# A change to a kernel

A Trainium2 kernel in raw Bass. Each change is traced through the code before it is run; then its result is given, and at the end why.

## The inputs

From the reference program:

~~~python
D_MODEL = 1024
BATCH = 1
SEQ = 512
DEPTH = 2
DEC_BATCH = 1
DEC_SEQ = 32
PAST_LEN = 1024
CHUNK = 64
N_MIXERS = 2
N_SB_LAYERS = (DEPTH + N_MIXERS - 1) // N_MIXERS
N_RW_LAYERS = DEPTH // N_MIXERS
SB_HEADS = 16
SB_HEAD_DIM = D_MODEL // SB_HEADS
Q_BLOCK = 128
RW_HEAD_DIM = 64
RW_HEADS = D_MODEL // RW_HEAD_DIM
RW_DECAY_LORA = max(32, int(round(1.8 * D_MODEL ** 0.5 / 32)) * 32)
RW_AAA_LORA = max(32, int(round(1.8 * D_MODEL ** 0.5 / 32)) * 32)
RW_MV_LORA = max(32, int(round(1.3 * D_MODEL ** 0.5 / 32)) * 32)
RW_GATE_LORA = max(32, int(round(0.6 * D_MODEL ** 0.8 / 32)) * 32)
RW_GN_EPS = 64e-5
N_MEM = 256
XA_HEADS = 4
XA_HEAD_DIM = D_MODEL // XA_HEADS
FFN_HIDDEN = ((8 * D_MODEL // 3 + 255) // 256) * 256
NORM_EPS = 1e-6
kernel_name = 'hybrid_stickbreak_rwkv7_stream'
~~~

The reference program's inputs, by name, type and shape:

~~~text
x_prompt: float32 [1, 512, 1024]
x_sample: float32 [1, 32, 1024]
mem_prompt: float32 [1, 256, 1024]
cache_sb_k: float32 [1, 1, 1024, 16, 64]
cache_sb_v: float32 [1, 1, 1024, 16, 64]
state_rwkv_wkv: float32 [1, 1, 16, 64, 64]
state_rwkv_shift: float32 [1, 1, 1024]
cache_mem_k: float32 [2, 1, 256, 4, 256]
cache_mem_v: float32 [2, 1, 256, 4, 256]
norm_mix: float32 [2, 1024]
norm_xattn: float32 [2, 1024]
norm_ffn: float32 [2, 1024]
norm_mem: float32 [2, 1024]
norm_final: float32 [1024]
sb_w_qkv: float32 [1, 1024, 3072]
sb_w_o: float32 [1, 1024, 1024]
rw_mu: float32 [1, 6, 1024]
rw_w_r: float32 [1, 1024, 1024]
rw_w_k: float32 [1, 1024, 1024]
rw_w_v: float32 [1, 1024, 1024]
rw_w_o: float32 [1, 1024, 1024]
rw_w0: float32 [1, 1024]
rw_w1: float32 [1, 1024, 64]
rw_w2: float32 [1, 64, 1024]
rw_a0: float32 [1, 1024]
rw_a1: float32 [1, 1024, 64]
rw_a2: float32 [1, 64, 1024]
rw_v0: float32 [0, 1024]
rw_v1: float32 [0, 1024, 32]
rw_v2: float32 [0, 32, 1024]
rw_g1: float32 [1, 1024, 160]
rw_g2: float32 [1, 160, 1024]
rw_k_k: float32 [1, 1024]
rw_k_a: float32 [1, 1024]
rw_r_k: float32 [1, 16, 64]
rw_lnx_w: float32 [1, 1024]
rw_lnx_b: float32 [1, 1024]
xa_w_q: float32 [2, 1024, 1024]
xa_w_kv: float32 [2, 1024, 2048]
xa_w_o: float32 [2, 1024, 1024]
ffn_w_gate_up: float32 [2, 1024, 5632]
ffn_w_down: float32 [2, 2816, 1024]
~~~

## The kernel

This version passes the check below. Parts that the changes do not touch are left out, as marked.

~~~python
from contextlib import ExitStack, contextmanager
import numpy as np
import concourse.bass as bass
from concourse import mybir
F32 = mybir.dt.float32
F32R = mybir.dt.float32r
I32 = mybir.dt.int32
BF16 = mybir.dt.bfloat16
ALU = mybir.AluOpType
ACT = mybir.ActivationFunctionType
AX_X = mybir.AxisListType.X
P = 128
D = 1024
KT = D // P
SEQ = 512
DEC = 32
T = SEQ + DEC
# ... lines 18 to 24 left out
FT = FF // P
DEPTH = 2
# ... lines 27 to 29 left out
REGION = KT * T
RING = 4
UNIT_KT = 8
# ... lines 33 to 37 left out
PRIMED = 1
# ... lines 39 to 54 left out
        self.base, self.splits, self.emptied = c.rounds, c.splits, list(c.emptied)
# ... lines 56 to 62 left out
def done(c, job, u, it=0):
    return c.unit_done[u % RING], it * job.rounds + (job.base + u // RING + 1)
def out_of(c, job, u, it=0):
# ... lines 66 to 73 left out
    def __init__(self, c, high, low, k=KT, t=T, high_at=0):
        self.high = c.region(high, k, t, high_at, F32R)
        self.full, self.low = c.region(low, k, t), c.region(low, k, t, dtype=F32R)
class Core:
    def __init__(self, nc, ctx, ins, outs):
# ... lines 79 to 83 left out
        self.high, self.high_r = self.aliased("weights_high", [P, 2, UNIT_KT, P])
# ... lines 85 to 92 left out
        self.slot_emptied = [nc.alloc_semaphore(f"slot_emptied{s}") for s in range(RING)]
# ... lines 94 to 96 left out
        self.emptied = [PRIMED] * RING
        self.jobs = []
# ... lines 99 to 122 left out
    def tile(self, name, shape, dtype=F32):
        return self.ctx.enter_context(self.nc.sbuf_tensor(name, shape, dtype))
# ... lines 125 to 128 left out
    def flat(self, r, n, at=0, dtype=F32):
        a = r * REGION + at
        if (a, n, dtype) not in self.views:
            name = f"words_{a}_{n}" + ("_r" if dtype == F32R else "")
            self.views[a, n, dtype] = self.nc.alloc_sbuf_tensor_at(name, [P, n], dtype, offset=self.base + 4 * a, align_bytes=4)
        return self.views[a, n, dtype][:]
def take_high(c, high, full):
    return c.nc.vector.tensor_scalar(high, full, 1.0, None, ALU.mult)
def take_low(c, low, full, high):
    return c.nc.vector.tensor_tensor(low, full, high.bitcast(F32), ALU.subtract)
# ... lines 139 to 155 left out
def multiply_unit(c, pe, job, it, u, x_ready=None, beside=None):
    nc, s, q = c.nc, u % RING, job.slot(u)
    w = job.tokens // 2 if job.tokens > 512 else job.tokens
    if job.parts:
        pe.wait_ge(c.weights_split[s], it * job.rounds + (job.splits + u // RING + 1))
    else:
        pe.wait_ge(c.weights_landed[s], it * (16 * job.rounds) + 16 * (job.base + u // RING + 1))
    if job.ready and u in job.ready:
        pe.wait_ge(*job.ready[u])
    if job.opens(u):
        pe.wait_ge(c.slot_emptied[q], it * len(job.closing(q)) + (job.emptied[q] + job.before(q, u)))
    if job.parts:
        high, low = c.high_r[:, s % 2], c.ring_r[:, s]
        x_high, x_low = job.parts(u)
        passes = [(high, x_high), (high, x_low), (low, x_high)]
    else:
        passes = [(c.ring[0:job.kp, s, :, 0:job.m(u)], job.moving(u))]
    n = job.kt(u)
    for k in range(n):
        if x_ready:
            pe.wait_ge(x_ready, k + 1)
        for h in range(job.tokens // w):
            for i, (weights, x) in enumerate(passes):
                last = nc.tensor.matmul(
                    c.psum[0:job.m(u), job.bank(q) + h, 0:w], weights[:, k, :], x[:, k, h * w:(h + 1) * w],
                    start=job.opens(u) and k == 0 and i == 0,
                    stop=job.closes(u) and k == n - 1 and i == len(passes) - 1)
        if beside:
            beside(k)
    last.then_inc(c.unit_done[s], 1)
def multiply_units(c, pe, job, norm=None):
# ... lines 187 to 191 left out
def split_unit(c, dve, job, it, u):
    s, n = u % RING, job.kt(u)
    full, low, high = c.ring[:, s, 0:n, :], c.ring_r[:, s, 0:n, :], c.high_r[:, s % 2, 0:n, :]
# ... lines 195 to 199 left out
    split = it * job.rounds + (job.splits + u // RING + 1)
# ... lines 201 to 228 left out
class Split:
    def __init__(self, c, name, full, high, low):
        self.c, self.full, self.high_part, self.low_part = c, full, high, low
        self.high, self.low = c.sem(name + "_high"), c.sem(name + "_low")
    def scalar(self, act):
        for k in range(KT):
            self.c.nc.scalar.activation(self.high_part[:, k, :], self.full[:, k, :], ACT.Copy).then_inc(self.high, 1)
    def vector(self, dve):
        for k in range(KT):
            dve.wait_ge(self.high, k + 1)
            take_low(self.c, self.low_part[:, k, :], self.full[:, k, :], self.high_part[:, k, :]).then_inc(self.low, 1)
# ... lines 240 to 248 left out
class Follow:
# ... lines 250 to 255 left out
        self.high, self.low = c.sem(name + "_high"), c.sem(name + "_low")
# ... lines 257 to 260 left out
        u, it = self.closing(k)
# ... lines 262 to 264 left out
    def scalar(self, act, k):
        nc = self.c.nc
        act.wait_ge(*out_of(self.c, self.job, *self.closing(k)))
        if self.high_part is not None:
            nc.scalar.activation(self.high_part[:, k, :], self.x[:, k, :], ACT.Identity, scale=self.gain[:, k:k + 1]).then_inc(self.high, 1)
        if k >= 3:
            act.wait_ge(self.totalled, k - 2)
        nc.scalar.activation(self.sq[k % 2] if k else self.total, self.x[:, k, :], ACT.Square).then_inc(self.squared, 1)
    def take_low(self, dve, k):
        dve.wait_ge(self.high, k + 1)
        self.c.nc.vector.scalar_tensor_tensor(out=self.low_part[:, k, :], in0=self.x[:, k, :], scalar=self.gain[:, k:k + 1],
                                              in1=self.high_part[:, k, :].bitcast(F32), op0=ALU.mult, op1=ALU.subtract).then_inc(self.low, 1)
# ... lines 277 to 282 left out
    def tensor(self, pe):
        c = self.c
        pe.wait_ge(self.totalled, KT - 1)
        for b in range(2):
            last = c.nc.tensor.matmul(c.psum[:, 6 + b, 0:HALF], c.ones[:], self.total[:, b * HALF:(b + 1) * HALF], start=True, stop=True)
        last.then_inc(self.summed, 1)
# ... lines 289 to 303 left out
        self.high, self.low = c.sem(name + "_high"), c.sem(name + "_low")
# ... lines 305 to 307 left out
    def scalar(self, act):
        nc = self.c.nc
        for k in range(KT + 1):
            if k < KT:
                if k >= 4:
                    act.wait_ge(self.summed, k - 3)
                nc.scalar.activation(self.sq[:, k % 4, :], self.x[:, k, :], ACT.Square).then_inc(self.squared, 1)
            if k >= 1:
                act.wait_ge(self.gained, k)
                nc.scalar.activation(self.parts.high[:, k - 1, :], self.parts.full[:, k - 1, :], ACT.Copy).then_inc(self.high, 1)
        act.wait_ge(self.meaned, 1)
        nc.scalar.activation(self.root, self.root, ACT.Sqrt).then_inc(self.rooted, 1)
    def tensor(self, pe):
        c = self.c
        for k in range(KT):
            pe.wait_ge(self.squared, k + 1)
            for b in range(self.nb):
                last = c.nc.tensor.matmul(c.psum[:, 6 + b, 0:self.w], c.ones[:], self.sq[:, k % 4, b * self.w:(b + 1) * self.w],
                                          start=k == 0, stop=k == KT - 1)
            last.then_inc(self.summed, 1)
    def vector(self, dve):
        for k in range(KT + 2):
            if k < KT:
                self.c.nc.vector.tensor_scalar(self.parts.full[:, k, :], self.x[:, k, :], self.gain[:, k:k + 1], None,
                                               ALU.mult).then_inc(self.gained, 1)
            j = k - 2
            if j >= 0:
                dve.wait_ge(self.high, j + 1)
                take_low(self.c, self.parts.low[:, j, :], self.parts.full[:, j, :], self.parts.high[:, j, :]).then_inc(self.low, 1)
# ... lines 337 to 345 left out
def project(c, job, nxt, by_vector, by_scalar, beside=None, norm=None, by_pool=None, starts=None):
# ... lines 347 to 394 left out
def scaled_to(c, dst, norm, scale=1.0):
# ... lines 396 to 493 left out
class Vectors:
    def __init__(self, c):
        self.c = c
        self.stack = [c.flat(5, P), c.flat(5, P, at=P)[0:56, :]]
        self.landed, self.turned, self.copied = c.nc.alloc_semaphore("vectors_landed"), c.sem("vectors_turned"), c.sem("vectors_copied")
        c.columns = c.tile("vector_columns", [P, P + 56])
        c.vec, self.loads = {}, []
        for t, rows, base in ((self.stack[0], ROWS_A, 0), (self.stack[1], ROWS_B, P)):
# ... lines 502 to 516 left out
    def copy(self, dve, bank):
        dve.wait_ge(self.turned, 1)
        self.c.nc.vector.tensor_copy(self.c.columns[:], self.c.psum[:, bank, 0:P + 56]).then_inc(self.copied, 1)
class Rows:
    def __init__(self, c, sources, stage, x, junk, stats, diag, inv, high, low):
# ... lines 522 to 524 left out
        self.landed = [c.nc.alloc_semaphore(f"x_rows_landed{m}") for m in range(len(sources))]
        self.turned, self.copied, self.high, self.low = (c.sem("x_" + n) for n in ("turned", "copied", "high", "low"))
# ... lines 527 to 545 left out
    def copy(self, dve, i):
        m, k = self.fills[i]
        w = self.sources[m].shape[0]
        dve.wait_ge(self.turned, i + 1)
        self.c.nc.vector.tensor_copy(self.x[:, k:k + 4, m * P:m * P + w],
                                     self.bank(i).rearrange("p (j t) -> p j t", j=4)[:, :, 0:w]).then_inc(self.copied, 1)
# ... lines 552 to 560 left out
    def take_low(self, dve, gain, k):
        dve.wait_ge(self.high, k + 1)
        self.c.nc.vector.scalar_tensor_tensor(out=self.low_part[:, k, :], in0=self.x[:, k, :], scalar=gain[:, k:k + 1],
                                              in1=self.high_part[:, k, :].bitcast(F32), op0=ALU.mult, op1=ALU.subtract).then_inc(self.low, 1)
# ... lines 565 to 595 left out
def project_qkv(c, job, nxt, x_rows, vectors, qkv, k_rows, v_rows, k_new, v_new, by_pool, past_loads, k_stored, v_stored):
# ... lines 597 to 606 left out
    with c.stage() as block:
# ... lines 608 to 667 left out
        def _(act):
# ... lines 669 to 677 left out
            for f in range(groups * tiles):
                g, i = divmod(f, tiles)
                cols = slice((g % 2) * 4 * P, (g % 2 + 1) * 4 * P)
                rows, new = (k_rows, k_new) if g < 2 else (v_rows, v_new)
# ... lines 682 to 695 left out
        self.k_landed, self.v_landed = ([c.nc.alloc_semaphore(f"past_{x}_landed{i}") for i in range(2)] for x in "kv")
# ... lines 697 to 702 left out
def stick_breaking(c, q, k, v_rows, v_new, past, o, spaces, v_stored):
    nc = c.nc
    spaces = [list(w) for w in spaces]
# ... lines 706 to 737 left out
    o_done, o_copied, so_done, so_copied = c.sem("o_done"), c.sem("o_copied"), c.sem("sample_o_done"), c.sem("sample_o_copied")
    with c.stage() as block:
# ... lines 740 to 938 left out
        def _(act):
# ... lines 940 to 955 left out
            def copy_out(p):
                act.wait_ge(o_done, p + 1)
                nc.scalar.copy(o[:, p, 0:SEQ], c.psum[:, 7, :]).then_inc(o_copied, 1)
            for p in range(PAIRS):
# ... lines 960 to 973 left out
                nc.scalar.copy(past_kt[:, 512:PAST], c.psum[:, 7, :]).then_inc(past_kt_hi, 1)
# ... lines 975 to 986 left out
                nc.scalar.activation(r_high, sps["s"][:, 0:PAIR_WORDS], ACT.Copy).then_inc(sp_high["s"], 1)
            weights_s(PAIRS - 1)
            copy_out(PAIRS - 1)
class Memory:
    def __init__(self, c, name, source, gain, rows, junk, stats, high, low):
        self.c, self.source, self.gain, self.rows, self.junk = c, source, gain, rows, junk
        self.total, self.root, self.inv = (stats[:, 2 * i:2 * i + 2] for i in range(3))
        self.high_part, self.low_part = high, low
        self.landed, self.squared, self.rooted, self.inverted, self.scaled, self.turned, self.high, self.low = (
            c.sem(name + x) for x in ("_landed", "_squared", "_rooted", "_inverted", "_scaled", "_turned", "_high", "_low"))
    def load(self, act):
        act.dma_start(self.rows, self.source.rearrange("(m p) d -> p m d", p=P)).then_inc(self.landed, 16)
    def normalise(self, act):
        nc = self.c.nc
        act.wait_ge(self.landed, 16)
        for m in range(NMEM // P):
            if m:
                act.wait_ge(self.squared, m)
            nc.scalar.activation(self.junk, self.rows[:, m, :], ACT.Square, accum_out=self.total[:, m:m + 1]).then_inc(self.squared, 1)
        act.wait_ge(self.squared, NMEM // P)
        nc.scalar.activation(self.root, self.total, ACT.Ln, scale=1.0 / D, bias=self.c.eps[:, 0:1]).then_inc(self.rooted, 1)
# ... lines 1008 to 1010 left out
        for m in range(NMEM // P):
            nc.scalar.activation(self.rows[:, m, :], self.rows[:, m, :], ACT.Identity, scale=self.inv[:, m:m + 1]).then_inc(self.scaled, 1)
    def tile(self, k):
        return self.c.psum[:, 6 + k // 2 % 2, (k % 2) * NMEM:(k % 2 + 1) * NMEM]
    def turn(self, pe, g):
        c = self.c
        pe.wait_ge(self.scaled, NMEM // P)
# ... lines 1018 to 1022 left out
        last.then_inc(self.turned, 1)
    def take_high(self, act, g):
        act.wait_ge(self.turned, g + 1)
        for k in (2 * g, 2 * g + 1):
            self.c.nc.scalar.activation(self.high_part[:, k, :], self.tile(k), ACT.Identity, scale=self.gain[:, k:k + 1]).then_inc(self.high, 1)
    def take_low(self, dve, g):
        dve.wait_ge(self.high, 2 * g + 2)
        for k in (2 * g, 2 * g + 1):
            self.c.nc.vector.scalar_tensor_tensor(out=self.low_part[:, k, :], in0=self.tile(k), scalar=self.gain[:, k:k + 1],
                                                  in1=self.high_part[:, k, :].bitcast(F32), op0=ALU.mult, op1=ALU.subtract).then_inc(self.low, 1)
def mix_and_query(c, name, layer, o, kv, xq, nxt, mem, norm, kv_out, kv_rows, q_out, cached, s_kt, stored, split=None):
# ... lines 1034 to 1039 left out
    with c.stage() as block:
# ... lines 1041 to 1046 left out
        def _(pe):
            def turn_rows(i):
                pe.wait_ge(*out_of(c, kv, 4 * i + 3))
# ... lines 1050 to 1087 left out
        def _(dve):
# ... lines 1089 to 1103 left out
            for u in range(xq.per):
                dve.wait_ge(*done(c, xq, u))
# ... lines 1106 to 1111 left out
                nc.vector.scalar_tensor_tensor(out=halves(q_out[:, u:u + 1, :]), in0=psum_of(c, xq, u), scalar=(D // XH) ** -0.5,
                                               in1=norm.inverse(), op0=ALU.mult, op1=ALU.mult).then_inc(c.slot_emptied[xq.slot(u)], 1)
            for u in range(kv.per - AHEAD):
                dve.wait_ge(*done(c, kv, u))
                split_unit(c, dve, kv, 0, u + AHEAD)
        @block.scalar
        def _(act):
            def copy_rows(i):
                for m in range(MT):
                    act.wait_ge(rows_turned, MT * i + m + 1)
                    nc.scalar.copy(kv_rows[:, m, 4 * i * P:4 * (i + 1) * P], c.psum[:, 6 + m, :]).then_inc(rows_copied, 1)
# ... lines 1123 to 1132 left out
            for s in range(RING):
                act.wait_ge(c.unit_done[s], xq.base)
            for src, rows in cached:
                act.dma_start(rows, src.rearrange("(m p) d -> p m d", p=P)).then_inc(cached_landed, 16)
            for g in range(4):
                act.wait_ge(cached_turned, g + 1)
                nc.scalar.copy(s_kt[:, 2 * g:2 * g + 2, :], c.psum[:, 6 + g % 2, :].rearrange("p (j n) -> p j n", j=2)).then_inc(cached_copied, 1)
            for u in range(kv.per):
                act.wait_ge(*done(c, kv, u))
                nc.scalar.copy(kv_out[:, u, :], psum_of(c, kv, u)).then_inc(c.slot_emptied[kv.slot(u)], 1)
                if u in (7, 11, 15):
                    copy_rows(u // 4 - 1)
            copy_rows(3)
            act.wait_ge(rows_copied, 4 * MT)
            for i, out in enumerate(("prompt_mem_k", "prompt_mem_v")):
                act.dma_start(c.outs[out][layer, 0].rearrange("(m p) h d -> p m (h d)", p=P), kv_rows[:, :, i * D:(i + 1) * D]).then_inc(stored, 16)
def cross_attention(c, name, q, kv, kv_rows, s_kt, s_v, o, scratch, rows_stored):
# ... lines 1150 to 1161 stand in the diff
            self.prob, self.prob_s = part(QT, NMEM), part(NMEM)[0:DEC, :]
            self.prob_t, self.prob_ts = part(MT, SEQ), part(MT, DEC)
            self.neg_max, self.total, self.inverse = part(QT + 1), part(QT + 1), part(QT + 1)
            bank = [c.psum[:, 4 * g + b, :] for b in range(4)]
            self.z = c.psum[:, 4 * g:4 * g + 2, :].rearrange("p b (i n) -> p (b i) n", i=2)
            self.wide = bank[0:2]
            self.z_s = bank[2][0:DEC, 0:NMEM]
# ... lines 1169 to 1180 stand in the diff
        @block.sync
        def _(sp):
            sp.wait_ge(rows_stored, 32)
        @block.gpsimd
        def _(pool):
            with pool.Fori(0, XH // 2) as it:
                for g, hd in enumerate(heads):
                    pool.wait_ge(s("scored_s", g), it + PRIMED)
                    nc.gpsimd.tensor_copy(hd.q, q[:, bass.ds(it * 4 + 2 * g, 2), :]).then_inc(s("q_staged", g), 1)
                for g, hd in enumerate(heads):
                    pool.wait_ge(s("weighed", g), it * 2 + PRIMED)
                    nc.gpsimd.tensor_copy(hd.v, kv_rows[:, :, bass.ds(it * 4 * P + (D + 2 * g * P), 2 * P)]).then_inc(s("v_staged", g), 1)
                    pool.wait_ge(s("weighed_s", g), it + PRIMED)
                    nc.gpsimd.tensor_copy(hd.s_v, s_v[:, :, bass.ds(it * 4 * P + 2 * g * P, 2 * P)]).then_inc(s("s_v_staged", g), 1)
        @block.tensor
        def _(pe):
            with pe.Fori(0, XH // 2) as it:
                def keys(t, g, kk):
                    return t[:, bass.ds(it * 4 + (2 * g + kk), 1), :].rearrange("p o n -> p (o n)")
                for g, hd in enumerate(heads):
                    pe.wait_ge(s("q_staged", g), it + 1)
                    pe.wait_ge(s("o_copied", g), it * 2 + PRIMED)
# ... lines 1203 to 1210 left out
                for g, hd in enumerate(heads):
                    pe.wait_ge(s("o_s_copied", g), it + PRIMED)
                    pe.wait_ge(s("scaled", g), it * (QT + 1) + QT + 1)
                    for m in range(MT):
                        for i in range(QT):
                            last = nc.tensor.transpose(hd.wide[m][:, i * P:(i + 1) * P], hd.prob[:, i, m * P:(m + 1) * P], c.ident[:])
                        last.then_inc(s("turned", g), 1)
                    for m in range(MT):
                        last = nc.tensor.transpose(hd.turned_s[:, m * DEC:(m + 1) * DEC], hd.prob_s[:, m * P:(m + 1) * P], c.ident[0:DEC, 0:DEC])
                    last.then_inc(s("turned_s", g), 1)
                for g, hd in enumerate(heads):
                    pe.wait_ge(s("copied", g), it * 2 + 2)
                    pe.wait_ge(s("v_staged", g), it + 1)
                    for e in range(2):
# ... lines 1225 to 1227 left out
                        last.then_inc(s("weighed", g), 1)
                    pe.wait_ge(s("copied_s", g), it + 1)
                    pe.wait_ge(s("s_v_staged", g), it + 1)
                    for e in range(2):
                        for m in range(MT):
                            last = nc.tensor.matmul(hd.o_s[:, e * DEC:(e + 1) * DEC], hd.s_v[:, m, e * P:(e + 1) * P], hd.prob_ts[:, m, :],
                                                    start=m == 0 and e == 0, stop=m == MT - 1, skip_group_check=True)
                    last.then_inc(s("weighed_s", g), 1)
        @block.vector
        def _(dve):
            with dve.Fori(0, XH // 2) as it:
                for g, hd in enumerate(heads):
                    dve.wait_ge(s("scored", g), it + 1)
                    nc.vector.tensor_reduce(hd.neg_max[:, 0:QT], hd.z, AX_X, ALU.max, negate=True).then_inc(s("maxed", g), 1)
                    dve.wait_ge(s("scored_s", g), it + 1 + PRIMED)
                    nc.vector.tensor_reduce(hd.neg_max[0:DEC, QT:QT + 1], hd.z_s, AX_X, ALU.max, negate=True).then_inc(s("maxed_s", g), 1)
                for g, hd in enumerate(heads):
                    dve.wait_ge(s("exped", g), it * QT + QT)
                    nc.vector.reciprocal(hd.inverse[:, 0:QT], hd.total[:, 0:QT]).then_inc(s("inverted", g), 1)
                    dve.wait_ge(s("exped_s", g), it + 1)
                    nc.vector.reciprocal(hd.inverse[0:DEC, QT:QT + 1], hd.total[0:DEC, QT:QT + 1]).then_inc(s("inverted", g), 1)
                    dve.wait_ge(s("inverted", g), it * 2 + 2)
                    for i in range(QT):
                        nc.vector.tensor_scalar(hd.prob[:, i, :], hd.prob[:, i, :], hd.inverse[:, i:i + 1], None, ALU.mult).then_inc(s("scaled", g), 1)
                    nc.vector.tensor_scalar(hd.prob_s, hd.prob_s, hd.inverse[0:DEC, QT:QT + 1], None, ALU.mult).then_inc(s("scaled", g), 1)
                for g, hd in enumerate(heads):
# ... lines 1254 to 1265 stand in the diff
                for g, hd in enumerate(heads):
                    act.wait_ge(s("maxed", g), it + 1)
                    for i in range(QT):
                        nc.scalar.activation(hd.prob[:, i, :], hd.z[:, i, :], ACT.Exp, bias=hd.neg_max[:, i:i + 1],
                                             accum_out=hd.total[:, i:i + 1]).then_inc(s("exped", g), 1)
                    act.wait_ge(s("maxed_s", g), it + 1)
                    nc.scalar.activation(hd.prob_s, hd.z_s, ACT.Exp, bias=hd.neg_max[0:DEC, QT:QT + 1],
                                         accum_out=hd.total[0:DEC, QT:QT + 1]).then_inc(s("exped_s", g), 1)
                for g, hd in enumerate(heads):
                    act.wait_ge(s("turned", g), it * 2 + 2)
                    nc.scalar.copy(hd.prob_t[:, 1, :], hd.wide[1]).then_inc(s("copied", g), 1)
# ... lines 1277 to 1285 stand in the diff
    silu_taken, multiplied, high, low, scaled = (c.sem(name + x) for x in (
        "_silu_taken", "_multiplied", "_hidden_high", "_hidden_low", "_scaled"))
    down.ready = {0: (low, 8), 1: (low, 15), 2: (low, FT)}
    def two(ap):
        return ap.rearrange("p (a b) -> p a b", a=2)
    def gate(it, i):
        nc.vector.wait_ge(*done(c, up, 2 * i, it))
        nc.vector.tensor_tensor(two(gated[:, i, :]), c.psum[:, 4 * i:4 * i + 2, 0:HALF], norm.inverse(),
                                ALU.mult).then_inc(c.slot_emptied[2 * i], 1)
    def multiply(it, i):
        full, tile_high, tile_low = (t[:, bass.ds(it * 2 + i, 1), :] for t in (hidden.full, hidden.high, hidden.low))
        nc.vector.wait_ge(*done(c, up, 2 * i + 1, it))
        nc.vector.tensor_tensor(halves(full), c.psum[:, 4 * i + 2:4 * i + 4, 0:HALF], norm.inverse(),
                                ALU.mult).then_inc(c.slot_emptied[2 * i + 1], 1)
        nc.vector.wait_ge(*out_of(c, up, 2 * i + 1, it))
        nc.vector.wait_ge(silu_taken, it * 2 + (i + 1))
        nc.vector.tensor_tensor(full, full, gated[:, i:i + 1, :], ALU.mult).then_inc(multiplied, 1)
        nc.vector.wait_ge(multiplied, it * 2 + (i + 1))
        take_high(c, tile_high, full).then_inc(high, 1)
        nc.vector.wait_ge(high, it * 2 + (i + 1))
        take_low(c, tile_low, full, tile_high).then_inc(low, 1)
    with c.stage() as block:
        @block.sync
        def _(sp):
            stream_weights(c, sp, o, up)
            stream_weights(c, sp, up, down)
# ... lines 1312 to 1326 stand in the diff
            with pe.Fori(0, down.iters) as it:
                for u in range(down.per):
                    multiply_unit(c, pe, down, it, u)
            tail.tensor(pe)
        @block.gpsimd
        def _(pool):
            norm.pool(pool)
# ... lines 1334 to 1340 stand in the diff
            norm.take_root(act)
            with act.Fori(0, up.iters) as it:
                for i in range(2):
                    act.wait_ge(*out_of(c, up, 2 * i, it))
                    nc.scalar.activation(gated[:, i, :], gated[:, i, :], ACT.Silu).then_inc(silu_taken, 1)
            nc.scalar.preload_act_table_set("natural_log_exp_and_others")
            for k in range(KT):
                tail.scalar(act, k)
            tail.take_root(act)
# ... lines 1350 to 1356 stand in the diff
                if u + AHEAD < o.per:
                    split_unit(c, dve, o, 0, u + AHEAD)
                else:
                    split_unit(c, dve, up, 0, u + AHEAD - o.per)
                if u >= 1:
                    norm.take_low(dve, u - 1)
            norm.take_low(dve, KT - 1)
            split_unit(c, dve, up, 0, 2)
            dve.wait_ge(norm.inverted, 1)
            gate(0, 0)
            split_unit(c, dve, up, 0, 3)
            multiply(0, 0)
            with dve.Fori(1, up.iters) as it:
                split_unit(c, dve, up, it, 0)
                gate(it - 1, 1)
                split_unit(c, dve, up, it, 1)
                multiply(it - 1, 1)
                split_unit(c, dve, up, it, 2)
                gate(it, 0)
                split_unit(c, dve, up, it, 3)
# ... lines 1377 to 1381 left out
            for n in range(down.n):
                if n % 3 == 2:
                    tail.add(dve, n // 3)
                else:
                    dve.wait_ge(*done(c, down, n % down.per, n // down.per))
                if n + AHEAD < down.n:
                    split_unit(c, dve, down, (n + AHEAD) // down.per, (n + AHEAD) % down.per)
            dve.wait_ge(tail.inverted, 1)
            for k in range(KT):
                nc.vector.scalar_tensor_tensor(out=out[:, k, :], in0=tail.x[:, k, :], scalar=tail.gain[:, k:k + 1], in1=tail.inv,
                                               op0=ALU.mult, op1=ALU.mult).then_inc(scaled, 1)
            dve.wait_ge(scaled, KT)
class Mix:
    def __init__(self, c, name, h, xx, m, parts):
        self.c, self.h, self.xx, self.m, self.parts = c, h, xx, m, parts
        self.mixed, self.high, self.low = c.sem(name + "_mixed"), c.sem(name + "_high"), c.sem(name + "_low")
    def mix(self, dve, k):
        at = self.m * KT + k
        self.c.nc.vector.scalar_tensor_tensor(out=self.parts.full[:, k, :], in0=self.xx[:, k, :], scalar=self.c.vec["rw_mu"][:, at:at + 1],
                                              in1=self.h[:, k, :], op0=ALU.mult, op1=ALU.add).then_inc(self.mixed, 1)
    def take_high(self, act, k):
        act.wait_ge(self.mixed, k + 1)
        self.c.nc.scalar.activation(self.parts.high[:, k, :], self.parts.full[:, k, :], ACT.Copy).then_inc(self.high, 1)
    def take_low(self, dve, k):
        dve.wait_ge(self.high, k + 1)
        take_low(self.c, self.parts.low[:, k, :], self.parts.full[:, k, :], self.parts.high[:, k, :]).then_inc(self.low, 1)
def time_mix(c, r, k, v, h, xx, mixed, parts, A, B, R, K, V, bonus, gate_low):
# ... lines 1409 to 1434 left out
    with c.stage() as block:
# ... lines 1436 to 1524 left out
        def _(dve):
            for n in range(KT):
                nc.vector.tensor_tensor(xx[:, n, 1:T], h[:, n, 0:T - 1], h[:, n, 1:T], ALU.subtract).then_inc(s["shifted"], 1)
            dve.wait_ge(s["shifted"], KT)
            nc.vector.tensor_scalar(xx[:, :, 0:1], h[:, :, 0:1], -1.0, None, ALU.mult).then_inc(s["shifted"], 1)
            nc.vector.tensor_tensor(xx[:, :, SEQ:SEQ + 1], c.vec["state_rwkv_shift"].rearrange("p (k o) -> p k o", o=1),
                                    h[:, :, SEQ:SEQ + 1], ALU.subtract).then_inc(s["shifted"], 1)
# ... lines 1532 to 1720 left out
        self.turned, self.x = take(L), take(L)
        self.w, self.u = take(L), take(L)
        self.state, self.faded = [take(L), take(L)], take(L)
def wkv(c, spaces, A, B, R, K, V, y, stored):
# ... lines 1725 to 1763 left out
    wide = c.flat(1, 6 * REGION).rearrange("p (r n) -> p r n", r=6)
# ... lines 1765 to 1771 left out
    with c.stage() as block:
# ... lines 1773 to 1887 left out
        def _(act):
            def rows(e, done, ready, n, src, dst):
# ... lines 1890 to 2063 left out
class GroupNorm:
# ... lines 2065 to 2068 left out
        self.high, self.low = c.sem("gn_high"), c.sem("gn_low")
# ... lines 2070 to 2121 left out
    def scale(self, dve, p):
# ... lines 2123 to 2131 left out
        nc.vector.tensor_tensor(halves(self.parts.full[:, p:p + 1, :]), self.gate, halves(y), ALU.mult).then_inc(self.full, 1)
    def take_low(self, dve, p):
        dve.wait_ge(self.high, p + 1)
        take_low(self.c, self.parts.low[:, p, :], self.parts.full[:, p, :], self.parts.high[:, p, :]).then_inc(self.low, 1)
def gate_and_query(c, name, layer, o, kv, xq, nxt, gn, mem, norm, kv_out, kv_rows, q_out, cached, s_kt, stored, states_stored):
# ... lines 2137 to 2142 left out
    with c.stage() as block:
# ... lines 2144 to 2153 left out
        def _(pe):
            def turn_rows(i):
                if i == 0:
                    pe.wait_ge(*out_of(c, kv, kv.per - 1))
# ... lines 2158 to 2194 left out
            pe.wait_ge(gn.full, PAIRS)
            pe.wait_ge(*out_of(c, kv, kv.per - 1))
# ... lines 2197 to 2211 left out
        def _(dve):
# ... lines 2213 to 2237 left out
            for u in range(xq.per):
                dve.wait_ge(*done(c, xq, u))
# ... lines 2240 to 2243 left out
                nc.vector.scalar_tensor_tensor(out=halves(q_out[:, u:u + 1, :]), in0=psum_of(c, xq, u), scalar=(D // XH) ** -0.5,
                                               in1=norm.inverse(), op0=ALU.mult, op1=ALU.mult).then_inc(c.slot_emptied[xq.slot(u)], 1)
        @block.scalar
        def _(act):
            def keep(j):
                act.wait_ge(*done(c, kv, j))
                nc.scalar.copy(kv_out[:, j, :], psum_of(c, kv, j)).then_inc(c.slot_emptied[kv.slot(j)], 1)
            def copy_rows(i):
                for m in range(MT):
                    act.wait_ge(rows_turned, MT * i + m + 1)
                    nc.scalar.copy(kv_rows[:, m, 4 * i * P:4 * (i + 1) * P], c.psum[:, 6 + m, :]).then_inc(rows_copied, 1)
# ... lines 2255 to 2282 left out
            for i, out in enumerate(("prompt_mem_k", "prompt_mem_v")):
                act.dma_start(c.outs[out][layer, 0].rearrange("(m p) h d -> p m (h d)", p=P), kv_rows[:, :, i * D:(i + 1) * D]).then_inc(stored, 16)
            norm.take_root(act)
            for s in range(RING):
                act.wait_ge(c.unit_done[s], xq.base)
            for src, rows in cached:
                act.dma_start(rows, src.rearrange("(m p) d -> p m d", p=P)).then_inc(cached_landed, 16)
            for g in range(4):
                act.wait_ge(cached_turned, g + 1)
                nc.scalar.copy(s_kt[:, 2 * g:2 * g + 2, :], c.psum[:, 6 + g % 2, :].rearrange("p (j n) -> p j n", j=2)).then_inc(cached_copied, 1)
def store_rows(c, name, x, stage, groups):
    nc = c.nc
    turned, copied, stored = c.sem(name + "_turned"), c.sem(name + "_copied"), c.sem(name + "_stored")
    steps = [(g, k) for g in range(len(groups)) for k in range(0, KT, 4)]
    with c.stage() as block:
        @block.tensor
        def _(pe):
            for i, (g, k) in enumerate(steps):
                t0, n, _ = groups[g]
                if i >= 4:
                    pe.wait_ge(copied, i - 3)
                for j in range(4):
                    last = nc.tensor.transpose(c.psum[0:n, i % 4, j * P:(j + 1) * P], x[:, k + j, t0:t0 + n], c.ident[:])
                last.then_inc(turned, 1)
        @block.vector
        def _(dve):
            for i, (g, k) in enumerate(steps):
                n = groups[g][1]
                dve.wait_ge(turned, i + 1)
                nc.vector.tensor_copy(stage[0:n, g, k * P:(k + 4) * P], c.psum[0:n, i % 4, :]).then_inc(copied, 1)
        @block.sync
        def _(sp):
            for g, (_, n, out) in enumerate(groups):
                sp.wait_ge(copied, 2 * g + 2)
                sp.dma_start(out, stage[0:n, g, :]).then_inc(stored, 16)
            sp.wait_ge(stored, 16 * len(groups))
def build(nc, ins, outs):
    with ExitStack() as ctx:
        c = Core(nc, ctx, ins, outs)
        x, h = c.region(0), c.region(1)
        h_parts, o_parts = Parts(c, 8, 1), Parts(c, 5, 1)
        xo_parts = Parts(c, 5, 2)
        xq_parts = [(c.region(2, dtype=F32R), c.region(r, dtype=F32R)) for r in (7, 5)]
        mem_parts = [[c.region(r, t=NMEM, at=i * KT * NMEM, dtype=F32R) for i in range(2)] for r in (8, 5)]
        ff_high, ff_low = c.region(8, dtype=F32R), c.region(1, dtype=F32R)
        qkv = c.region(2, k=3 * KT)
        xqs = [c.region(5), c.region(1)]
        hidden = Parts(c, 5, 2, k=FT)
# ... lines 2331 to 2337 stand in the diff
        w_qkv = ins["sb_w_qkv"][0]
        def square_job(w, high, low):
            return Job(KT, KT, columns(w), parts=lambda u: (high, low), per=KT, slot=lambda u: u % 3)
        def kv_job(layer):
            return Job(2 * KT, KT, columns(ins["xa_w_kv"][layer]), parts=lambda u: mem_parts[layer], tokens=NMEM,
                       per=2 * KT, slot=lambda u: u % (3 - layer))
        def up_job(layer):
            w = ins["ffn_w_gate_up"][layer].rearrange("(k p) m -> p k m", p=P)
            return Job(2 * FT, KT, lambda it, u: w[:, :, bass.ds(it * (2 * P) + (u // 2) * P + (u % 2) * FF, P)],
                       parts=lambda u: (ff_high, ff_low))
        def down_job(layer):
            w = ins["ffn_w_down"][layer].rearrange("(k p) m -> p k m", p=P)
            cuts = [0, 8, 15, FT]
            def part(u):
                return tuple(t[:, cuts[u % 3]:cuts[u % 3 + 1], :] for t in (hidden.high, hidden.low))
            return Job(3 * KT, lambda u: cuts[u % 3 + 1] - cuts[u % 3],
                       lambda it, u: w[:, cuts[u % 3]:cuts[u % 3 + 1], bass.ds(it * (4 * P) + (u // 3) * P, P)],
                       parts=part, slot=lambda u: u // 3, opens=lambda u: u % 3 == 0,
                       closes=lambda u: u % 3 == 2, per=3 * RING)
        qkv_job = Job(3 * KT, KT, lambda it, u: w_qkv.rearrange("(k p) m -> p k m", p=P)[:, :, (u * P + D) % (3 * D):(u * P + D) % (3 * D) + P],
# ... lines 2358 to 2362 left out
        for layer in range(DEPTH):
            layer_jobs.append(dict(
                kv=kv_job(layer), xq=square_job(ins["xa_w_q"][layer], *xq_parts[layer]),
                xo=square_job(ins["xa_w_o"][layer], xo_parts.high, xo_parts.low), up=up_job(layer), down=down_job(layer)))
# ... lines 2367 to 2372 left out
        layer_jobs[1]["kv"].bank = lambda q: q
        states_stored = nc.alloc_semaphore("states_stored")
        mem_stored = [nc.alloc_semaphore(f"mem_rows_landed{layer}") for layer in range(DEPTH)]
# ... lines 2376 to 2379 left out
        def attend_memory(layer, o_job, split, nxt, gain, gn=None):
            jobs = layer_jobs[layer]
            n = f"xa{layer}"
            s_k, s_v = (ins[name][layer, 0].rearrange("m h d -> m (h d)") for name in ("cache_mem_k", "cache_mem_v"))
            mem = Memory(c, n + "_mem", ins["mem_prompt"][0], c.vec["norm_mem"][:, layer * KT:], mem_rows, junk, mem_stats, *mem_parts[layer])
            norm = Follow(c, n + "_norm", x, o_job, last_of, c.vec["norm_xattn"][:, layer * KT:], *xq_parts[layer])
            cached = [(s_k, s_rows[layer][0]), (s_v, s_rows[layer][1])]
            kv, rows, xq = kvs[layer], kv_rows[layer], xqs[layer]
            if gn:
                gate_and_query(c, n, layer, o_job, jobs["kv"], jobs["xq"], jobs["xo"], gn, mem, norm, kv, rows, xq, cached, s_kt,
                               mem_stored[layer], states_stored)
# ... lines 2391 to 2400 stand in the diff
        past = Past(c, *([c.flat(r, PAST, at=at + i * PAST) for i in range(2)] for r, at in ((7, 2 * D), (6, 0))))
        k_stored, v_stored = nc.alloc_semaphore("k_rows_stored"), nc.alloc_semaphore("v_rows_stored")
        project_qkv(c, qkv_job, sbo_job, x_rows, vectors, qkv, k_rows, v_rows, k_new, v_new, wkv_constants(c),
                    lambda sp: (past.load_k(sp, 0), past.load_k(sp, 1)), k_stored, v_stored)
        stick_breaking(c, qkv[:, 0:KT, :], qkv[:, KT:2 * KT, :], v_rows, v_new, past, h,
                       [(4, 0, REGION), (8, 0, 2 * REGION), (6, 2 * PAST, REGION - 2 * PAST)], v_stored)
        A, B, r_out, k_out, v_out, sw = (c.flat(1, 6 * REGION)[:, i * REGION:(i + 1) * REGION].rearrange("p (k t) -> p k t", k=KT) for i in range(6))
        mixes = [Parts(c, 7, 6), Parts(c, 5, 8), Parts(c, 7, 6)]
        rkv = [square_job(ins[w][0], p.high, p.low) for w, p in zip(("rw_w_r", "rw_w_k", "rw_w_v"), mixes)]
        rkv[2].slot = lambda u: u % 2
        attend_memory(0, sbo_job, Split(c, "sb_o", o_parts.full, o_parts.high, o_parts.low), rkv[0], c.vec["norm_mix"][:, KT:])
        bonus = c.region(8)
        time_mix(c, *rkv, h, c.region(2), [c.region(3), c.region(4), c.region(5)], mixes, A, B, r_out, k_out, v_out, bonus, gate_low)
        spaces = [(c.flat(7, REGION), REGION, 0), (c.flat(6, REGION - DEC, at=DEC), REGION - DEC, 0), (c.ring_words(), RING * UNIT_KT * P, 0),
                  (c.flat(9, 6 * T, at=2 * T), 6 * T, 0), (c.high[:].rearrange("p s k n -> p (s k n)"), 2 * UNIT_KT * P, 0)]
        c.free_semaphores()
        wkv(c, spaces, A, B, r_out, k_out, v_out, A, states_stored)
        gn = GroupNorm(c, A, bonus, gate_low, c.region(2, k=2, t=D), out_parts)
        attend_memory(1, o_job, None, None, c.vec["norm_final"], gn)
        rows = outs["y_prompt"][0].rearrange("(g p) d -> g p d", p=P)
# ... lines 2421 to 2432 left out
def kernel(**inputs):
# ... lines 2434 to 2439 left out
    for name in _INS:
        a = _np.ascontiguousarray(inputs[name])
        arrays[f"in_{name}_dram"] = a
        ins[name] = nc.dram_tensor(f"in_{name}_dram", a.shape, _mybir.dt.from_np(a.dtype), kind="ExternalInput").ap()
    for name, shape in _OUTS:
        outs[name] = nc.dram_tensor(f"out_{name}_dram", shape, _mybir.dt.float32, kind="ExternalOutput").ap()
# ... lines 2446 to 2448 left out
~~~

## The check

Each version is built for the chip and then run in the instruction-level simulator with its race detector on. The run must end, and the outputs must be finite and agree with the reference within bounds. A version can fail by a data race, a semaphore race, a deadlock, NaN or inf, wrong values, a read of memory that it has not written, or a refusal by the build. The simulator fills memory that was never written with NaN and refuses most reads of bytes that still belong to an earlier tile.

## Change 1, to the kernel above

~~~diff
--- before.py
+++ after.py
@@ -1150,12 +1150,16 @@
     nc = c.nc
     MT = NMEM // P
     QT = SEQ // P
-    at = [0]
+    spaces = [list(w) for w in scratch]
     def part(*shape):
         n = int(np.prod(shape))
-        ap = c.flat(scratch, n, at=at[0])
-        at[0] += n
-        return ap if len(shape) == 1 else ap.rearrange("p (a b) -> p a b", a=shape[0])
+        for w in spaces:
+            if w[2] >= n:
+                ap = c.flat(w[0], n, at=w[1])
+                w[1] += n
+                w[2] -= n
+                return ap if len(shape) == 1 else ap.rearrange("p (a b) -> p a b", a=shape[0])
+        raise AssertionError("no space")
     class Head:
         def __init__(self, g):
             self.q, self.v, self.s_v = part(2, T), part(MT, 2 * P), part(MT, 2 * P)
@@ -1169,12 +1173,17 @@
             self.turned_s, self.o_s = bank[3][:, 0:MT * DEC], bank[3][:, MT * DEC:MT * DEC + 2 * DEC]
             self.sems = {}
             for x in ("q_staged", "v_staged", "s_v_staged", "scored", "maxed", "maxed_s", "exped", "exped_s", "inverted",
-                      "scaled", "turned", "copied", "turned_s", "copied_s"):
+                      "scaled", "turned", "copied", "turned_s", "copied_s", "o_taken", "o_s_taken"):
                 self.sems[x] = c.sem(f"{name}_{x}{g}")
             for x in ("scored_s", "weighed", "weighed_s", "o_copied", "o_s_copied"):
                 self.sems[x] = c.sem(f"{name}_{x}{g}", primed=True)
     heads = [Head(g) for g in range(2)]
-    assert at[0] <= 3 * REGION
+    def tile(t, it, g, e):
+        return t[:, bass.ds(it * 4 + (2 * g + e), 1), 0:SEQ].rearrange("p o t -> p (o t)")
+    def tiles_s(t, it, g):
+        return t[:, bass.ds(it * 4 + 2 * g, 2), SEQ:T]
+    def out_s(hd):
+        return hd.o_s.rearrange("p (e t) -> p e t", e=2)
     def s(x, g):
         return heads[g].sems[x]
     with c.stage() as block:
@@ -1254,12 +1263,11 @@
                     dve.wait_ge(s("turned", g), it * 2 + 1)
                     nc.vector.tensor_copy(hd.prob_t[:, 0, :], hd.wide[0]).then_inc(s("copied", g), 1)
                 for g, hd in enumerate(heads):
-                    dve.wait_ge(s("weighed", g), it * 2 + 1 + PRIMED)
-                    nc.vector.tensor_scalar(o[:, bass.ds(it * 4 + 2 * g, 1), 0:SEQ].rearrange("p o t -> p (o t)"), hd.wide[0],
-                                            1.0, None, ALU.mult).then_inc(s("o_copied", g), 1)
-                    dve.wait_ge(s("weighed_s", g), it + 1 + PRIMED)
-                    nc.vector.tensor_scalar(o[:, bass.ds(it * 4 + 2 * g, 2), SEQ:T], hd.o_s.rearrange("p (e t) -> p e t", e=2),
-                                            1.0, None, ALU.mult).then_inc(s("o_s_copied", g), 1)
+                    for e in range(2):
+                        dve.wait_ge(s("o_taken", g), it * 2 + e + 1)
+                        take_low(c, tile(o.low, it, g, e), hd.wide[e], tile(o.high, it, g, e)).then_inc(s("o_copied", g), 1)
+                    dve.wait_ge(s("o_s_taken", g), it + 1)
+                    take_low(c, tiles_s(o.low, it, g), out_s(hd), tiles_s(o.high, it, g)).then_inc(s("o_s_copied", g), 1)
         @block.scalar
         def _(act):
             with act.Fori(0, XH // 2) as it:
@@ -1277,9 +1285,12 @@
                     act.wait_ge(s("turned_s", g), it + 1)
                     nc.scalar.copy(hd.prob_ts, hd.turned_s.rearrange("p (m t) -> p m t", m=MT)).then_inc(s("copied_s", g), 1)
                 for g, hd in enumerate(heads):
-                    act.wait_ge(s("weighed", g), it * 2 + 2 + PRIMED)
-                    nc.scalar.copy(o[:, bass.ds(it * 4 + (2 * g + 1), 1), 0:SEQ].rearrange("p o t -> p (o t)"), hd.wide[1]).then_inc(s("o_copied", g), 1)
-def feed_forward(c, name, o, up, down, nxt, split, norm, tail, hidden, gated, out):
+                    for e in range(2):
+                        act.wait_ge(s("weighed", g), it * 2 + e + 1 + PRIMED)
+                        nc.scalar.activation(tile(o.high, it, g, e), hd.wide[e], ACT.Copy).then_inc(s("o_taken", g), 1)
+                    act.wait_ge(s("weighed_s", g), it + 1 + PRIMED)
+                    nc.scalar.activation(tiles_s(o.high, it, g), out_s(hd), ACT.Copy).then_inc(s("o_s_taken", g), 1)
+def feed_forward(c, name, o, up, down, nxt, norm, tail, hidden, gated, out):
     nc = c.nc
     for job in (o, up, down):
         job.begin(c)
@@ -1312,15 +1323,16 @@
             stream_weights(c, sp, down, nxt)
         @block.tensor
         def _(pe):
+            def sum_norm(k):
+                if k == 1:
+                    pe.wait_ge(c.slot_emptied[3], up.emptied[3])
+                    norm.tensor(pe)
             for u in range(o.per):
-                multiply_unit(c, pe, o, 0, u, split.low if u == 0 else None)
-            multiply_unit(c, pe, up, 0, 0, norm.low)
-            pe.wait_ge(c.slot_emptied[3], up.emptied[3])
-            norm.tensor(pe)
-            for u in range(1, RING):
+                multiply_unit(c, pe, o, 0, u)
+            for u in range(RING):
                 if u == 3:
                     pe.wait_ge(norm.meaned, 1)
-                multiply_unit(c, pe, up, 0, u)
+                multiply_unit(c, pe, up, 0, u, norm.low if u == 0 else None, sum_norm if u == 1 else None)
             with pe.Fori(1, up.iters) as it:
                 for u in range(RING):
                     multiply_unit(c, pe, up, it, u)
@@ -1334,7 +1346,6 @@
             tail.pool(pool)
         @block.scalar
         def _(act):
-            split.scalar(act)
             for k in range(KT):
                 norm.scalar(act, k)
             nc.scalar.preload_act_table_set("natural_log_exp_and_others")
@@ -1350,7 +1361,6 @@
         @block.vector
         def _(dve):
             split_unit(c, dve, o, 0, 0)
-            split.vector(dve)
             split_unit(c, dve, o, 0, 1)
             for u in range(o.per):
                 norm.add(dve, u)
@@ -2331,7 +2341,7 @@
         kvs = [c.region(r, k=2 * KT, t=NMEM) for r in (3, 7)]
         kv_rows = [c.region(r, k=2, t=2 * D) for r in (4, 8)]
         s_rows = [[c.region(r, k=2, t=D, at=i * 2 * D) for i in range(2)] for r in (1, 3)]
-        scratch = [7, 4]
+        scratch = [[(7, 0, 3 * REGION)], [(4, 0, REGION), (9, 0, REGION), (6, 0, 2 * D)]]
         mem_rows, s_kt = c.region(6, k=2, t=D), c.region(6, t=NMEM, at=2 * D)
         junk, mem_stats = c.flat(9, D, at=6 * T), c.flat(9, 6, at=6 * T + D)
         gated = c.region(9, k=2, at=6 * T)
@@ -2391,10 +2401,10 @@
             else:
                 mix_and_query(c, n, layer, o_job, jobs["kv"], jobs["xq"], jobs["xo"], mem, norm, kv, rows, xq, cached, s_kt,
                               mem_stored[layer], split)
-            cross_attention(c, n, xq, kv, rows, s_kt, s_rows[layer][1], xo_parts.full, scratch[layer], mem_stored[layer])
+            cross_attention(c, n, xq, kv, rows, s_kt, s_rows[layer][1], xo_parts, scratch[layer], mem_stored[layer])
             norm = Follow(c, n + "_ffn_norm", x, jobs["xo"], last_of, c.vec["norm_ffn"][:, layer * KT:], ff_high, ff_low)
             tail = Follow(c, n + "_out_norm", x, jobs["down"], last_part, gain)
-            feed_forward(c, n, jobs["xo"], jobs["up"], jobs["down"], nxt, Split(c, n + "_o", xo_parts.full, xo_parts.high, xo_parts.low),
+            feed_forward(c, n, jobs["xo"], jobs["up"], jobs["down"], nxt,
                          norm, tail, hidden, gated, h)
         k_rows, v_rows = (c.region(r, k=KEY_TILES, t=D) for r in (6, 5))
         k_new, v_new = (c.flat(7, D, at=i * D) for i in range(2))
~~~

### Trace

1. Hunks in order.
   - `part`: first fit over a list of (region, offset, words).
   - `Head`: semaphores `o_taken` and `o_s_taken` per head; helpers `tile`, `tiles_s`, `out_s`; the 3*REGION assert goes.
   - DVE tail: four `take_low` into `o.low` from banks `wide[e]`, and two from `o_s`.
   - ACT tail: `Copy` into `o.high`, for both halves and for the samples.
   - `feed_forward`: `split` is gone from the signature, PE, ACT and DVE. `norm.tensor` moves inside unit 1 of `up` through `beside`.
   - `build`: layer 1 scratch becomes (4), (9), (6, first 2D words); `xo_parts` is passed whole.

2. Does the scratch fit? REGION = 8*544 = 4352. Per head: q 1088, v 512, s_v 512, prob 1024, prob_s 256, prob_t 1024, prob_ts 64, three of 5, total 4495; two heads 8990. Layer 0 has 13056 in one span, so it takes regions 7, 8 and 286 words of 9, as before. Layer 1, head 0: region 4 takes q, v, s_v, prob, prob_s, leaving 960. prob_t goes to 9 at 0. prob_ts and the fives go to 4, leaving 881. Head 1: q to 9 (1024..2112), v to 4 (369 left), s_v to 9 (to 2624), prob to 9 (to 3648, 704 left), prob_s to 4 (113 left). prob_t needs 1024, so it takes 6 at 0..1024. The rest goes to 4, leaving 34. `raise AssertionError` is not reached.

3. Does layer 1 scratch overlap live data? `s_kt` is region 6 from 2D = 2048 to 4096; scratch there ends at 1024. `mem_rows` (6, 0..2048) serves the earlier stage's normalisation. `s_rows[1]` is 3, `kvs[1]` is 7, `kv_rows[1]` is 8, q is 1, x is 0, o is 5 and 2. Region 9: `junk` and `mem_stats` belong to memory normalisation, and `gated` to the feed-forward. `wkv` takes 9 from 2T to 8T as scratch, so only 0..2T can outlive it. The line placing `gate_low` is left out, but its printed consumer is `GroupNorm`, which runs in `gate_and_query`, a stage earlier. Nothing printed keeps region 9 alive through this stage, though the unseen lines leave some doubt.

4. `xo_parts = Parts(c, 5, 2)`: high in region 5. In layer 0, `xqs[0] = c.region(5)` is the q being read. Does ACT overwrite q early? At it=0, g=0, Pool copies q tiles 0,1 into `hd.q`; ACT writes high tiles 0,1. ACT waits `weighed >= e + 1 + PRIMED`. PE raises that only after scoring, which waited `q_staged >= 1`, raised by the completed copy. At it=1 Pool reads tiles 4..7 while ACT may still write 0..3. Indices `it * 4 + 2 * g + e` coincide tile for tile, and sample columns SEQ:T sit in the same tiles. The in-place reuse is ordered by `pe.wait_ge(s("q_staged", g), it + 1)`.

5. Layer 0's other regions: low is 2, the place of the old `full`; kvs 3, rows 4, s_rows 1, scratch 7 to 9. Layer 1: high in 5, last held `mem_parts[1]` and an xq part, both operands of the previous stage's matmuls. The old scratch covered 5, which is why it moved. No clash among printed regions.

6. PSUM collisions. ACT and DVE now both read every output bank. For e=0, ACT reads `wide[0]`, and its completion raises `o_taken` to 1; DVE waits `it * 2 + e + 1` = 1, then reads. Meanwhile ACT reads `wide[1]`, another bank. `o_s` in bank 3 follows the same order through `o_s_taken`. PE, after the e=0 increment, writes `wide[1]` and then bank 3, while ACT is on `wide[0]`. The Trainium skill's PSUM page makes even two reads on one bank collide; here each pair on one bank has a semaphore between.

7. Can PE overwrite a bank early? `o_copied` is primed at 1 and DVE adds two per trip: 3 after it=0. PE at it=1 waits 2 + PRIMED = 3. Each DVE increment implies ACT finished through `o_taken`, so both readers are covered. `o_s_copied` becomes 2 after trip 0, and PE waits 1 + PRIMED = 2. DVE is now the only incrementer of `o_copied` after priming, so no mixture of sources can meet the wait.

8. Cycles? ACT's tail needs `weighed` and `weighed_s` in PE's order g0, g1; PE there waits `copied`, `copied_s`, `v_staged`, `s_v_staged`, all raised earlier in the ACT and DVE programs and by Pool. Pool waits `weighed >= 2it + 1`, met at it=0 by priming and at it=1 by both of trip 0. DVE's tail waits only on ACT. No cycle.

9. DVE no longer waits `weighed` itself; does `prob_t[:, 0]` lose protection? Its next write waits `turned`, which PE raises after the previous trip's weighing matmuls in program order. MATMULs complete in order, so it holds.

10. Operand legality: `take_low` has one PSUM input and one SBUF input `high.bitcast(F32)`, within the one-PSUM-input rule. Outputs are F32R in SBUF. A dynamic `bass.ds` slice with bitcast already occurs in `multiply`. Shapes are [128,512] on both sides, and [128,2,32] for samples. Tiles 4it+2g+e cover 0..7 in both halves, so the o job reads no unwritten word. Values match the old split: rounded copy, then exact difference.

11. Feed-forward. The o matmuls have no `x_ready`; high and low come from the preceding stage. Remaining waits on `split.low` are all removed with its producers, and the call arguments match the new signature. Nothing printed still reads `xo_parts.full`.

12. `sum_norm` at k=1 of unit 1: `up` slot 1 accumulates in banks 2,3, while `norm.tensor` opens and closes banks 6,7, so the clearing of bits stays in those banks. The wait on `slot_emptied[3]` still precedes it. Could it starve? It needs `totalled >= 7`, fed by ACT squares and the follower's adding, which need only o's outputs. Unit 1's own split (issued by DVE at u=7) and slot 1 come before DVE's `wait_ge(norm.inverted, 1)`. DVE's split of up unit 2 needs unit 0, whose `norm.low` reaches 8 beforehand. Unit 3 keeps `norm.meaned` before rewriting banks 6,7. `last` in `multiply_unit` is local, so `unit_done` stays on the unit's own last matmul.

13. Semaphore count: plus four, minus two per layer. The total is not printed, and the limit is the 256 on the core, of which some are reserved.

14. Weighing: no fault follows from the printed lines. The riskiest new access is the layer 0 write of `o.high` over q in region 5, closed by PE's `q_staged` wait ahead of `weighed`. Residual doubt sits in region 9's hidden users and the semaphore total. The forecast is a pass.

Verdict before the run: it passes the check (chance of passing: 86 in 100).

### Result

The version passed the check. It also gave the right result on a Trainium2 chip.

## Why change 1 passed

A near version read memory that it had not written, or went out of bounds:

~~~text
RuntimeError: Attempt to read data for sbuf tensor words_20800_1024_18270 (id: 154) accessed memory that's potentially conflicting with
  - words_21760_4352_r_59 (line 133, 
~~~

From that version to this one:

~~~diff
--- before.py
+++ after.py
@@ -1151,10 +1151,14 @@
     MT = NMEM // P
     QT = SEQ // P
-    at = [0]
+    spaces = [list(w) for w in scratch]
     def part(*shape):
         n = int(np.prod(shape))
-        ap = c.flat(scratch, n, at=at[0])
-        at[0] += n
-        return ap if len(shape) == 1 else ap.rearrange("p (a b) -> p a b", a=shape[0])
+        for w in spaces:
+            if w[2] >= n:
+                ap = c.flat(w[0], n, at=w[1])
+                w[1] += n
+                w[2] -= n
+                return ap if len(shape) == 1 else ap.rearrange("p (a b) -> p a b", a=shape[0])
+        raise AssertionError("no space")
     class Head:
         def __init__(self, g):
@@ -1175,5 +1179,4 @@
                 self.sems[x] = c.sem(f"{name}_{x}{g}", primed=True)
     heads = [Head(g) for g in range(2)]
-    assert at[0] <= 3 * REGION
     def tile(t, it, g, e):
         return t[:, bass.ds(it * 4 + (2 * g + e), 1), 0:SEQ].rearrange("p o t -> p (o t)")
@@ -2339,5 +2342,5 @@
         kv_rows = [c.region(r, k=2, t=2 * D) for r in (4, 8)]
         s_rows = [[c.region(r, k=2, t=D, at=i * 2 * D) for i in range(2)] for r in (1, 3)]
-        scratch = [7, 4]
+        scratch = [[(7, 0, 3 * REGION)], [(4, 0, REGION), (9, 0, REGION), (6, 0, 2 * D)]]
         mem_rows, s_kt = c.region(6, k=2, t=D), c.region(6, t=NMEM, at=2 * D)
         junk, mem_stats = c.flat(9, D, at=6 * T), c.flat(9, 6, at=6 * T + D)
~~~

The easiest place to break was the layer 1 scratch. `xo_parts = Parts(c, 5, 2)` puts `o.high` in region 5, and this change writes it inside `cross_attention`.

REGION is 4352, so region 4 starts at word 17408. Under `scratch = [7, 4]` with linear placement, head 0's q, v, s_v, prob and prob_s take 3392 words. `prob_t` then lands at 20800 to 21824, while region 5 starts at 21760. The last 64 words of `prob_t` are the first 64 of `o.high`. The message names exactly these: `words_20800_1024` and `words_21760_4352_r`. The likely pair is a weighing matmul reading `prob_t` and ACT's `Copy` into `tile(o.high, ...)`; the message does not name instructions.

In the passing kernel the stage wrote only `xo_parts.full` in region 2, and region 5 was filled later by `split.scalar(act)`, after the scratch was dead.

The line that keeps this version right is `[(4, 0, REGION), (9, 0, REGION), (6, 0, 2 * D)]`, with a `part` that never crosses a span. `prob_t` of head 0 goes to region 9 at 0, head 1's to region 6 at 0 to 1024, below `s_kt` at 2048. The deciding rule, one owner for bytes in live use, comes from the message and the check.

The trace in hindsight. The forecast was right. Steps 2 and 3 decided it: the placement recounts exactly (960, 881, 369, 704, 113 and 34 words left, `prob_t` of head 1 in region 6). Step 5 gives the near version's cause: "The old scratch covered 5, which is why it moved", though without the 64-word overlap. Step 14 ranks the layer 0 write over q as the riskiest access; that one is ordered too, but the near run broke in the layer 1 scratch.

Step 3 on region 9 and step 13 on the semaphore total rested on left-out lines; the pass settles both for the build and simulator, and the right result on the chip agrees.

To carry over. When a stage begins writing an output part that a later stage used to write, compare that part's word range with every scratch piece of the stage, per layer, piece by piece. A scratch total within its limit does not show that the span avoids the new output.
